# A change to a kernel

A Trainium2 kernel in raw Bass. Each change is traced through the code before it is run; then its result is given, and at the end why.

## The inputs

From the reference program:

~~~python
D_MODEL = 1024
BATCH = 1
SEQ = 512
DEPTH = 2
GRID_W = 64
CTX_LEN = 256
HEAD_DIM = 64
ROPE_THETA = 10000.0
Q_BLOCK = 128
EPS = 1e-6
GLA_HEADS = 4
GLA_DK = 32
GLA_DV = 64
GLA_WIDTH = GLA_HEADS * GLA_DV
GLA_GATE_RANK = 16
GLA_GATE_NORM = 16.0
GLA_CHUNK = 64
MLA_HEADS = 6
MLA_NOPE = 64
MLA_ROPE = 32
MLA_V = 64
MLA_Q_LORA = 256
MLA_KV_LORA = 256
MLA_WIDTH = MLA_HEADS * MLA_V
GQA_HEADS = 6
GQA_KV_HEADS = 2
GQA_GROUP = GQA_HEADS // GQA_KV_HEADS
GQA_WIDTH = GQA_HEADS * HEAD_DIM
D_MIX = GLA_WIDTH + MLA_WIDTH + GQA_WIDTH
GLA_COLS = (GLA_HEADS * GLA_DK, GLA_HEADS * GLA_DK, GLA_WIDTH, GLA_WIDTH, 2 * GLA_GATE_RANK)
MLA_COLS = (MLA_Q_LORA, MLA_KV_LORA, MLA_ROPE, MLA_WIDTH)
GQA_COLS = (GQA_HEADS * HEAD_DIM, GQA_KV_HEADS * HEAD_DIM, GQA_KV_HEADS * HEAD_DIM, GQA_WIDTH)
IN_COLS = GLA_COLS + MLA_COLS + GQA_COLS
D_IN = sum(IN_COLS)
kernel_name = 'hybrid_gla_mla_gqa_diffusion_trunk'
_drawn_inputs = setup_inputs
def setup_inputs(seed: int = 0) -> dict:
    key = jax.random.key(seed)
    ks = jax.random.split(key, 24)
    f32 = jnp.float32
    L = DEPTH
    def nrm(k, shape, s):
        return jax.random.normal(k, shape, f32) * s
    def gain(k, shape):
        return 1.0 + 0.02 * jax.random.normal(k, shape, f32)
    return {
        'x': nrm(ks[0], (BATCH, SEQ, D_MODEL), 1.0),
        'c': nrm(ks[1], (BATCH, D_MODEL), 1.0),
        'ctx': nrm(ks[2], (BATCH, CTX_LEN, D_MODEL), 1.0),
        'c_ctx': nrm(ks[3], (D_MODEL,), 1.0),
        'norm_w': gain(ks[4], (L, D_MODEL)),
        'w_mod': nrm(ks[5], (L, D_MODEL, 3 * D_MODEL), D_MODEL ** -0.5),
        'b_mod': nrm(ks[6], (L, 3 * D_MODEL), 0.01),
        'w_in': nrm(ks[7], (L, D_MODEL, D_IN), D_MODEL ** -0.5),
        'gla_w_a_fwd': nrm(ks[8], (L, GLA_GATE_RANK, GLA_HEADS * GLA_DK), GLA_GATE_RANK ** -0.5),
        'gla_b_a_fwd': nrm(ks[9], (L, GLA_HEADS * GLA_DK), 0.1),
        'gla_w_a_bwd': nrm(ks[10], (L, GLA_GATE_RANK, GLA_HEADS * GLA_DK), GLA_GATE_RANK ** -0.5),
        'gla_b_a_bwd': nrm(ks[11], (L, GLA_HEADS * GLA_DK), 0.1),
        'gla_norm_w': gain(ks[12], (L, GLA_DV)),
        'mla_q_norm_w': gain(ks[13], (L, MLA_Q_LORA)),
        'mla_w_uq': nrm(ks[14], (L, MLA_Q_LORA, MLA_HEADS * (MLA_NOPE + MLA_ROPE)), MLA_Q_LORA ** -0.5),
        'mla_kv_norm_w': gain(ks[15], (L, MLA_KV_LORA)),
        'mla_w_ukv': nrm(ks[16], (L, MLA_KV_LORA, MLA_HEADS * (MLA_NOPE + MLA_V)), MLA_KV_LORA ** -0.5),
        'gqa_q_norm_w': gain(ks[17], (L, HEAD_DIM)),
        'gqa_k_norm_w': gain(ks[18], (L, HEAD_DIM)),
        'w_out': nrm(ks[19], (L, D_MIX, D_MODEL), D_MIX ** -0.5),
        'final_norm_w': gain(ks[20], (D_MODEL,)),
    }
def setup_inputs(seed=0):
    import zlib
    import numpy as np
    out = dict(_drawn_inputs(seed))
    spreads = {}
    factors = {'norm_w': 4.242,
     'b_mod': 3.903,
     'gla_b_a_fwd': 3.726,
     'gla_b_a_bwd': 4.498,
     'gla_norm_w': 8.0,
     'mla_q_norm_w': 8.0,
     'mla_kv_norm_w': 8.0,
     'gqa_q_norm_w': 8.0,
     'gqa_k_norm_w': 8.0,
     'final_norm_w': 2.947}
    for name, (base, spread) in spreads.items():
        noise = np.random.default_rng([zlib.crc32(name.encode()), seed]).standard_normal(out[name].shape)
        drawn = base * np.exp(spread * noise) if base else spread * noise
        out[name] = jnp.asarray(drawn.astype(out[name].dtype))
    for name, factor in factors.items():
        out[name] = (out[name] * factor).astype(out[name].dtype)
    return out
~~~

## The kernel

This version passes the check below. Parts that the changes do not touch are left out, as marked.

~~~python
from contextlib import ExitStack
import numpy as np
import concourse.bass as bass
from concourse import mybir
ALU = mybir.AluOpType
ACT = mybir.ActivationFunctionType
F32 = mybir.dt.float32
F32R = mybir.dt.float32r
BF16 = mybir.dt.bfloat16
I32 = mybir.dt.int32
AX = mybir.AxisListType.X
P = 128
DEPTH = 2
D = 1024
KD = D // P
NC_TOK, NL_TOK = 256, 512
T = NC_TOK + NL_TOK
TILES = T // P
CTX, LAT = (0, NC_TOK), (NC_TOK, NL_TOK)
# ... lines 20 to 22 left out
MLA_H, NOPE, ROPE, LORA = 6, 64, 32, 256
# ... lines 24 to 84 left out
class Tally:
    def __init__(self, before=None):
        self.before = before
# ... lines 88 to 90 left out
    def sem(self, stage):
        if stage not in self.sems:
            self.sems[stage] = self.ctx.enter_context(self.nc.semaphore(stage))
            self.count[stage] = 0
        return self.sems[stage]
    def up(self, stage, *step, by=1):
        s = self.sem(stage)
        self.count[stage] += by
        self.mark[(stage, step)] = self.count[stage]
        return s, by
    def dma(self, stage, *step):
        return self.up(stage, *step, by=16)
    def at(self, stage, *step):
        return self.sem(stage), self.before.mark[(stage, step)] if self.before else 1
    def let_go(self, group, stage, *step):
        self.freed.setdefault(group, []).append((stage, step))
    def bank(self, group):
        return self.before.order.index(group) % RING if self.before else 0
def build(nc, tally, a, out):
    up, dma, at, let_go = tally.up, tally.dma, tally.at, tally.let_go
    with ExitStack() as ctx:
        tally.ctx, tally.nc = ctx, nc
        def sb(name, shape, dt=F32):
            return ctx.enter_context(nc.sbuf_tensor(name, shape, dt))
        def twice(name, shape):
            with nc.sbuf_tensor(name + "_parts", shape, F32R) as parts:
                pass
            return sb(name, shape), parts
        banks = [ctx.enter_context(nc.psum_tensor(f"bank{i}", [P, 512], F32)) for i in range(RING)]
        pv_banks = [ctx.enter_context(nc.psum_tensor(f"pv{i}", [P, 512], F32)) for i in range(2)]
        def ps(*group):
            return banks[tally.bank(group)]
# ... lines 123 to 129 stand in the diff
              for o in (3072, 2048)]
        qbd = [hA[:, 4096 + 512 * d:4608 + 512 * d].rearrange("p (h t) -> p h t", h=4) for d in range(2)]
        Sbd = [hA[:, 5120 + 512 * d:5632 + 512 * d].rearrange("p (c h v) -> p c h v", c=2, h=4)
               for d in range(2)]
        W, w_lo = twice("W", [P, 2, KD, 512])
        XA = sb("XA", [P, TILES * D])
        X = XA[:].rearrange("p (t n) -> p t n", t=TILES)
        Ef = [XA[:, d * T:(d + 1) * T] for d in range(2)]
        ki = [XA[:, (2 + d) * T:(3 + d) * T] for d in range(2)]
        qd = [XA[:, (4 + d) * T:(5 + d) * T] for d in range(2)]
        kd = [XA[:, (6 + d) * T:(7 + d) * T] for d in range(2)]
# ... lines 141 to 143 left out
        YA, y_lo = twice("YA", [P, KD * T])
        xn = YA[:].rearrange("p (t n) -> p t n", t=TILES)
        Y = YA[:].rearrange("p (k t) -> p k t", k=KD)
        glaqk, glaqk_parts = twice("glaqk", [P, 2, T])
        small = sb("small", [P, T])
        cqkv = sb("cqkv", [P, 4, T])
        CQ = cqkv[:].rearrange("p f t -> p (f t)")
        gate = CQ[:, 0:2048].rearrange("p (s n) -> p s n", s=2)
        fnw = CQ[:, 2048:3072]
        gqk, gqk_parts = twice("gqk", [P, 4, T])
        glav, glav_parts = twice("glav", [P, TILES, 256])
# ... lines 155 to 160 stand in the diff
        tz = sb("tz", [P, 2, 512])
        rt = sb("rt", [P, 2, 512])
        cumA = sb("cumA", [P, 2 * T])
        cum = [cumA[:, d * T:(d + 1) * T] for d in range(2)]
        brow = cumA[:, 0:1024].rearrange("p (b n) -> p b n", b=2)
        modrow = cumA[:, 1024:1536]
        w_units = W[:].rearrange("p a k n -> p (a k n)").rearrange("p (b s k n) -> p b s k n", b=2, s=4, k=KD)
# ... lines 168 to 174 stand in the diff
        sel = con[:, C_SEL:C_SEL + 256].rearrange("p (s n) -> p s n", s=2)
        mask = [con[:, c:c + P].bitcast(I32) for c in (C_MF, C_MB)]
        headed = con[:, C_BD:C_BD + GLA_H]
        cosg, sing, tabm = (con[:, c:c + 512] for c in (C_COSG, C_SING, C_TABM))
        ones = sb("ones", [P, P])
        keep = sb("keep", [P, T], BF16)
        eps = sb("eps", [P, 1])
        vec = rt[0:V_ROWS, 0, 0:P]
        vt = sb("vt", [P, V_ROWS])
        vth = sb("vth", [P, V_ROWS])
        ct = sb("ct", [P, 2, 16])
        sc = sb("sc", [P, KD, 32])
        modc = sb("modc", [P, 16, 2])
        mA = sb("mA", [P, KD, 2])
        mB = sb("mB", [P, KD, 2])
        ssx = sb("ssx", [P, TILES])
        rx = sb("rx", [P, TILES])
        dec = sb("dec", [P, 2, NCHUNK])
        on = sq[:, 0, :].rearrange("p (b c) -> p b c", b=2)
        sqo = sq[:, 1, 0:256]
        ss4 = sb("ss4", [P, 2, 4])
# ... lines 196 to 201 stand in the diff
        y_hi, y_lo = (e[:].rearrange("p (k t) -> p k t", k=KD) for e in (y_hi, y_lo))
        h_hi = y_hi
        h_lo = [h_low[:, k, :] for k in range(5)] + [rounded[:, k, :] for k in range(2)] + [y_lo[:, KD - 1, :]]
# ... lines 205 to 209 left out
        heads = list(range(MLA_H + GQA_H))
        def qbs(l):
            return ([(0, 256, 256)] if l < DEPTH - 1 else []) + [(256, 512, T)]
# ... lines 213 to 217 left out
        def lat_of(l):
            return slice(NC_TOK, T) if l == DEPTH - 1 else slice(0, T)
# ... lines 220 to 225 left out
        def prob_reader(l, slot):
            per = sum(nk // P for _, _, nk in qbs(l))
# ... lines 228 to 235 left out
        def _(sp):
            def block_dma(i):
# ... lines 238 to 240 left out
                if i in AFTER_IN:
                    sp.wait_ge(*at("filled", "F", AFTER_IN[i], "z7", LAT))
# ... lines 243 to 245 left out
                sp.dma_start(dst, src[:, :, 512 * b:512 * b + 512]).then_inc(*dma(stage, i))
            def unit_dma(l, u):
# ... lines 248 to 254 left out
                for o, c, n in cols:
                    sp.dma_start(w_units[:, 0, slot, :, o:o + n], src[:, :, c:c + n])\
                        .then_inc(*dma(f"w_unit{slot}", l, u))
            def rows(r, n, src):
                sp.dma_start(vec[r:r + n, :], src).then_inc(*dma("vec_in"))
# ... lines 260 to 268 left out
            for r, name in ((V_GN, "gla_norm_w"), (V_QN, "gqa_q_norm_w"), (V_KN, "gqa_k_norm_w")):
                for half in range(2):
                    sp.dma_start(vec[r:r + 2, half * 64:half * 64 + 64], a[name]).then_inc(*dma("vec_in"))
            sp.dma_start(con[:, C_ID:C_ID + P], a["consts"][:, C_ID:C_ID + P]).then_inc(*dma("ident_in"))
            for t in range(TILES):
                src = a["ctx"][0, t * P:(t + 1) * P, :] if t < 2 else a["x"][0, (t - 2) * P:(t - 1) * P, :]
                sp.dma_start(X[:, t, :], src).then_inc(*dma("x_in", 0))
            for i in range(1, 4):
                block_dma(i)
            sp.dma_start(con[:, P:C_END], a["consts"][:, P:C_END]).then_inc(*dma("con_in"))
# ... lines 279 to 284 left out
        def _(pool):
# ... lines 286 to 289 left out
            pool.memset(vg[:, :, :, 64:128], 1.0).then_inc(*up("pool_init"))
            pool.memset(wa[:], 0.0).then_inc(*up("pool_init", "wa"))
            pool.wait_ge(*at("pool_init", "keep1"))
# ... lines 293 to 304 stand in the diff
                    pool.wait_ge(*at("filled", "ga", l - 1, 1, LAT))
                    pool.wait_ge(*at("filled", "sc", l - 1, heads[-1], 256, TILES - 1))
                pool.dma_start(wa[0:RANK, 0, :], a["gla_w_a_fwd"][l]).then_inc(*dma("wa_in", l))
                pool.dma_start(wa[RANK:2 * RANK, 1, :], a["gla_w_a_bwd"][l]).then_inc(*dma("wa_in", l))
# ... lines 309 to 316 stand in the diff
                for h in range(2):
                    w = w_units[:, 0, 0].rearrange("p k (g b s j) -> p k g b s j", g=4, b=2, s=2)
                    pool.tensor_copy(w[:, :, 3, :, 1 - h, :], w[:, :, 2, :, h, :]).then_inc(*up("swap_kr", l))
                pool.wait_ge(*at("wu_in", l))
# ... lines 321 to 323 left out
                pool.wait_ge(*at("filled", "F", l, "z7", LAT))
                pool.memset(hA[:, 2048:4096], 0.0).then_inc(*up("bd_zero", l))
                def head_ones(b):
                    pool.wait_ge(*at("bd_zero", l))
                    pool.memset(kh[b][96:97, :], 1.0).then_inc(*up("kh_ones", l, b))
                    pool.wait_ge(*at("kr_rope", l))
                    pool.wait_ge(*at("kh_ones", l, b))
                    pool.tensor_copy(kh[b][64:96, :], small[64:96, :]).then_inc(*up("kh_rope", l, b))
                head_ones(0)
                round_k(l, 0)
# ... lines 334 to 341 left out
                            .then_inc(*up("Sbd", l, t, d))
                pool.wait_ge(*at("filled", "o", l, TILES - 1))
                pool.wait_ge(*at("round_k", l, 0))
# ... lines 345 to 354 stand in the diff
                    for s in range(2):
                        pool.dma_start(brow[s:s + 1, b, :], a["b_mod"][l:l + 1, 2048 + 512 * b:2560 + 512 * b])\
# ... lines 357 to 363 stand in the diff
                        pool.wait_ge(*at("k_pad", l, 0, 1))
                    pool.memset(k_low[g][64:96, :].bitcast(F32), 0.0).then_inc(*up("k_pad", l, g, 0))
                    pool.memset(k_low[g][96:97, :].bitcast(F32), 1.0).then_inc(*up("k_pad", l, g, 1))
                pool.wait_ge(*at("k_pad", l, 1, 1))
                for b in range(2):
                    pool.wait_ge(*at("filled", "sc", l, MLA_H + b - 2, 256, TILES - 1))
# ... lines 370 to 377 left out
                pool.wait_ge(*at("pv_filled", l, MLA_H - 1, 256))
                if l == 0:
                    for t in range(TILES):
                        src = a["ctx"][0, t * P:(t + 1) * P, :] if t < 2 else a["x"][0, (t - 2) * P:(t - 1) * P, :]
                        pool.dma_start(X[:, t, :], src).then_inc(*dma("x_back", l))
                else:
                    pool.wait_ge(*at("x_saved", l - 1))
                    for t in range(2, TILES):
                        pool.dma_start(X[:, t, :], x_dram[(t - 2) * P:(t - 1) * P, :]).then_inc(*dma("x_back", l))
                if l == DEPTH - 1:
                    pool.dma_start(fnw, a["final_norm_w"].partition_broadcast(P)).then_inc(*dma("fnw_in"))
                if l < DEPTH - 1:
                    layer_weights(l + 1)
                    for t in range(2, TILES):
                        pool.wait_ge(*at("resid", l, t, 1))
                        pool.dma_start(x_dram[(t - 2) * P:(t - 1) * P, :], X[:, t, :]).then_inc(*dma("x_saved", l))
            for t in range(2, TILES):
                pool.wait_ge(*at("final", t))
                pool.dma_start(out[0, (t - 2) * P:(t - 1) * P, :], X[:, t, :]).then_inc(*dma("stored"))
            pool.wait_ge(*at("stored"))
        @block.scalar
        def _(act):
# ... lines 400 to 402 left out
            def mod_rows(l, b):
                if b < 4:
# ... lines 405 to 407 left out
                    act.activation(modrow, ps("mod", l, b)[:], ACT.Copy).then_inc(*up("modrow", l, b))
                    let_go(("mod", l, b), "modrow", l, b)
                else:
                    for s in range(2):
                        act.wait_ge(*at("filled", "gate", l, b - 4, s))
                        act.activation(gate[:, s, 512 * (b - 4):512 * (b - 3)], ps("gate", l, b - 4, s)[:],
                                       ACT.Copy).then_inc(*up("gate_row", l, b - 4, s))
# ... lines 415 to 440 left out
            for l in range(DEPTH):
# ... lines 442 to 448 left out
                def unit_high(u):
# ... lines 450 to 455 left out
                    act.activation(w_unit_parts[:, 1, slot], w_units[:, 0, slot], ACT.Copy).then_inc(*up("w_high", l, u))
# ... lines 457 to 469 left out
                for item in SEQ:
# ... lines 471 to 492 left out
                    elif item == "ga":
                        for d in range(2):
# ... lines 495 to 499 left out
                            act.wait_ge(*at("g_abs", l, d, LAT))
# ... lines 501 to 537 left out
                    elif item == "kdT":
                        for d in range(2):
                            for half in range(2):
                                act.wait_ge(*at("filled", "kdT", l, d, half))
                                act.wait_ge(*at("gla_factors", l, d))
                                act.activation(kdtok[d][:, 3 * half:3 * half + 3, :],
                                               ps("kdT", l, d, half)[:, 0:384].rearrange("p (t c) -> p t c", t=3),
                                               ACT.Copy).then_inc(*up("kdtok", l, d, half))
                                let_go(("kdT", l, d, half), "kdtok", l, d, half)
                act.preload_act_table_set("natural_log_exp_and_others")
                def o_out(t):
# ... lines 549 to 551 left out
                    act.activation(on[:, t % 2, :], ps("o", l, t)[:, 0:256], ACT.Copy).then_inc(*up("o_copy", l, t))
                    let_go(("o", l, t), "o_copy", l, t)
# ... lines 554 to 559 left out
                def head_in(h):
# ... lines 561 to 563 left out
                    for c in chunks_of("q", l):
                        act.wait_ge(*at("filled", "qp", l, h, c))
                        r = 64 if c == LAT else 96
                        act.activation(qh[b][0:r, c[0]:sum(c)], ps("qp", l, h, c)[0:r, 0:c[1]], ACT.Copy)\
# ... lines 568 to 584 stand in the diff
                        act.activation(k_twice[r][0:64, :], gqk[64 * r:64 * r + 64, 3, :], ACT.Copy)\
                            .then_inc(*up("k_once", l, r))
                    if part == 0:
                        act.wait_ge(*at("gqa_rope", l, 3))
                        act.wait_ge(*at("filled", "sc", l, h - 2, 256, TILES - 1))
                        if g % 2 == 0:
                            if g:
                                act.wait_ge(*at("q_low", l, h - 1))
                            act.activation(rounded[:, 0, lat], gqk[:, g // 2, lat], ACT.Copy)\
                                .then_inc(*up("q_rounded", l, g // 2))
                        act.activation(q_high[b][0:64, lat], src, ACT.Copy).then_inc(*up("q_high", l, h))
                    if part == 2:
                        act.activation(q_both[b][0:64, lat], src, ACT.Copy).then_inc(*up("q_both", l, h))
                def round_q(h):
                    if h >= 1:
                        act.wait_ge(*at("filled", "mx", l, h - 1, 256, TILES - 1, 1))
                    act.wait_ge(*at("q_in", l, h, LAT))
                    act.wait_ge(*at("q_rope", l, h))
                    act.activation(qr[:, lat_of(l)], qh[h % 2][0:96, lat_of(l)], ACT.Copy)\
                        .then_inc(*up("round_q", l, h))
                def recip(h, q0, nq):
# ... lines 606 to 610 left out
                    act.activation(rd[r:r + 64, 0:nq], pv[s:s + 64, 0:nq], ACT.Ln).then_inc(*up("den_ln", l, h, q0))
                    act.wait_ge(*at("den_ln", l, h, q0))
                    act.activation(rd[r:r + 64, 0:nq], rd[r:r + 64, 0:nq], ACT.Exp, scale=-1.0)\
                        .then_inc(*up("recip", l, h, q0))
                    recips.append((l, h, q0))
                def w_high(n, ks):
                    i = W_POS[("out", l, n)]
                    for k in ks:
# ... lines 619 to 628 left out
                        act.activation(w_hi[n][k], W[:, i % 2, k, :], ACT.Copy).then_inc(*up("w_hi", l, n, k))
                def y_high(ks):
                    for k in ks:
                        act.activation(y_hi[:, k, lat_of(l)], Y[:, k, lat_of(l)], ACT.Copy)\
                            .then_inc(*up("y_hi", l, k))
                def neg_max(h):
# ... lines 635 to 641 stand in the diff
                round_q(0)
                for t in out_tiles(l):
                    o_out(t)
# ... lines 645 to 647 left out
                for h in heads:
                    todo = [(q0, nq, kt) for q0, nq, nk in qbs(l) for kt in range(nk // P)]
                    more = h + 1 < len(heads)
                    if more:
                        if h == 0:
                            act.wait_ge(*at("filled", "o", l, TILES - 1))
                        if h + 1 < MLA_H:
# ... lines 655 to 657 left out
                    for j, (q0, nq, kt) in enumerate(todo):
# ... lines 659 to 661 left out
                        act.activation(prob[slot % 4][:, 0:nq], ps("sc", l, h, q0, kt)[:, 0:nq], ACT.Exp,
                                       scale=MLA_SCALE if h < MLA_H else GQA_SCALE)\
                            .then_inc(*up("prob", l, slot))
                        let_go(("sc", l, h, q0, kt), "prob", l, slot)
# ... lines 666 to 668 left out
                        if j == 0 and h + 1 < MLA_H:
                            round_q(h + 1)
                        if j < 2 and more and h + 1 >= MLA_H:
                            gqa_in(h + 1, j + 1)
                        m = mod_of_head(l, h)
                        if m and m[2] < 4 and j == MAX_FROM[l] - 2:
# ... lines 675 to 681 stand in the diff
                            act.wait_ge(*at("y_attn", l, MLA_H - 1, 256))
                            act.wait_ge(*at("y_gla", l, TILES - 1))
                            y_high((0, 1))
# ... lines 685 to 699 left out
        def _(dve):
            dve.wait_ge(*at("filled", "vec"))
            dve.tensor_copy(vt[:], ps("vec")[:, 0:V_ROWS]).then_inc(*up("vec_turned"))
            let_go(("vec",), "vec_turned")
# ... lines 704 to 738 left out
                        dve.wait_ge(*at("filled", "out", l - 1, out_tiles(l - 1)[-1], 1))
# ... lines 740 to 750 left out
            for l in range(DEPTH):
# ... lines 752 to 767 left out
                for item in SEQ:
                    for u in units_split_at(item):
                        unit_low(u)
                    if item == "small":
                        dve.wait_ge(*at("act_proj", l, "small", LAT))
# ... lines 773 to 798 left out
                    elif item[:3] == "tok":
                        for t in [int(item[3])]:
                            dve.wait_ge(*at("glav", l, t))
                            src = ps("tok", l, t)[:, 256:384].rearrange("p (g v) -> p g v", g=2)
                            for half in range(2):
                                dve.tensor_copy(vg[:, t, :, 128 * half:128 * half + 64], src)\
                                    .then_inc(*up("vg", l, t, half))
                            let_go(("tok", l, t), "vg", l, t, 1)
                    elif item == "ga":
                        for d in range(2):
# ... lines 809 to 816 left out
                            dve.wait_ge(*at("g_min", l, d, LAT))
# ... lines 818 to 832 left out
                    elif item == "glamul":
                        dve.wait_ge(*at("act_proj", l, "glaq", LAT))
                        dve.wait_ge(*at("act_proj", l, "glak", LAT))
                        for d in range(2):
# ... lines 837 to 840 left out
                            dve.tensor_copy(dec[:, d, :], Ef[d][:, e:T:CHUNK]).then_inc(*up("gla_dec", l, d))
# ... lines 842 to 863 left out
                    elif item[:4] == "rope":
# ... lines 865 to 871 left out
                        dve.wait_ge(*at("gqa_norm", l, i, LAT))
# ... lines 873 to 890 left out
                def a_in(t, d):
                    dve.wait_ge(*at("filled", "F", l, "z7", LAT))
# ... lines 893 to 929 left out
                def mla_v():
                    dve.wait_ge(*at("vm_ones", l))
                    for t in range(TILES):
                        dve.wait_ge(*at("filled", "vp", l, t))
                        src = ps("vp", l, t)[:, 0:384].rearrange("p (r e v) -> p r e v", r=3, e=2)
# ... lines 935 to 937 left out
                        let_go(("vp", l, t), "vm", l, t, 1)
                def q_rope(h):
                    p = ps("qp", l, h, LAT)
                    dve.wait_ge(*at("q_in", l, h, LAT))
# ... lines 942 to 949 left out
                    let_go(("qp", l, h, LAT), "q_mul", l, h, 1)
# ... lines 951 to 953 left out
                    dve.tensor_tensor(qh[h % 2][64:96, 256:T], rt[64:96, 0, :], rt[64:96, 1, :], ALU.add)\
                        .then_inc(*up("q_rope", l, h))
                def low_parts(h):
                    g, lat = h - MLA_H, lat_of(l)
                    row = 64 * (g % 2)
# ... lines 959 to 965 stand in the diff
                                          rounded[64 * r:64 * r + 64, 1, :].bitcast(F32), ALU.subtract)\
                            .then_inc(*up("k_low", l, r))
# ... lines 968 to 972 left out
                def maxima(h):
                    if h >= 2:
                        dve.wait_ge(*at("filled", "nm", l, h - 2, 256))
                    elif l:
                        dve.wait_ge(*at("filled", "nm", l - 1, 10 + h, 256))
                    for q0, nq, nk in qbs(l):
                        for t in range(q0 // P, (q0 + nq) // P):
                            if q0 == 0:
                                dve.wait_ge(*at("filled", "mx", l, h, q0, t, 0))
                                dve.tensor_reduce(nmx[:, h % 2, t:t + 1], ps("mx", l, h, q0, t, 0)[:, 0:256], AX,
                                                  ALU.max, negate=True).then_inc(*up("part_max", l, h, q0, t, 0))
                                let_go(("mx", l, h, q0, t, 0), "part_max", l, h, q0, t, 0)
                                continue
                            for half in range(2):
                                dve.wait_ge(*at("filled", "mx", l, h, q0, t, half))
                                if h and t == 2 and not half:
                                    dve.wait_ge(*at("neg_max", l, h - 1))
                                dve.tensor_reduce(mxp[:, t, half:half + 1], ps("mx", l, h, q0, t, half)[:, 0:384],
                                                  AX, ALU.max).then_inc(*up("part_max", l, h, q0, t, half))
                                let_go(("mx", l, h, q0, t, half), "part_max", l, h, q0, t, half)
                    dve.wait_ge(*at("part_max", l, h, 256, TILES - 1, 1))
                    dve.tensor_reduce(nmx[:, h % 2, 2:TILES], mxp[:, 2:TILES, :], AX, ALU.max, negate=True)\
                        .then_inc(*up("neg_max", l, h))
                last_y = [None]
                def normalise(h, q0, nq):
# ... lines 998 to 1009 left out
                    dve.tensor_tensor(y, un[r:r + 64, 0:nq], y, ALU.mult).then_inc(*up("y_attn", l, h, q0))
# ... lines 1011 to 1087 left out
        def _(pe):
# ... lines 1089 to 1095 left out
            def close(mm, *group):
                mm.then_inc(*up("filled", *group))
# ... lines 1098 to 1107 left out
            def mod(l, b):
# ... lines 1109 to 1111 left out
                for r in range(2):
                    for j in range(4):
                        k = 4 * r + j
                        mm = pe.matmul(p[32 * j:32 * j + 32, :], sc[:, k, :], W[:, i % 2, k, :], start=(r == 0),
# ... lines 1116 to 1118 left out
            def mod_turn(l, b):
                if b < 4:
                    q = open_("modT", l, b)
                    pe.wait_ge(*at("modrow", l, b))
                    for f in range(4):
                        mm = pe.transpose(q[:, P * f:P * f + P], modrow[:, P * f:P * f + P], ident)
# ... lines 1125 to 1134 left out
            for l in range(DEPTH):
                for k in range(KD):
                    for part, tiles in ((0, (0, 1)), (1, (2, 3, 4, 5))):
                        p = open_("xT", l, k, part)
                        for j, t in enumerate(tiles):
                            pe.wait_ge(*at("xhat", l, t))
                            mm = pe.transpose(p[:, P * j:P * j + P], xn[:, t, P * k:P * k + P], ident)
                        close(mm, "xT", l, k, part)
                for item in SEQ:
                    if item[:3] == "tok":
                        for t in [int(item[3])]:
# ... lines 1146 to 1151 left out
                            for k in range(KD):
                                pe.matmul(o, h_hi[:, k, tok], high[:, :, k, :], start=(k == 0), stop=False)
                                pe.matmul(o, h_hi[:, k, tok], low[:, :, k, :], start=False, stop=False)
                                mm = pe.matmul(o, h_lo[k][:, tok], high[:, :, k, :], start=False, stop=(k == KD - 1))
                            close(mm, "tok", l, t)
                    elif item in UNIT_OF:
# ... lines 1158 to 1160 left out
                        for c in chunks_of(item, l):
                            p = open_("F", l, item, c)
                            for k in range(KD):
# ... lines 1164 to 1167 left out
                                mm = pe.matmul(p[:, 0:c[1]], high[:, k, :], h_lo[k][:, toks], start=False,
                                               stop=(k == KD - 1))
                            close(mm, "F", l, item, c)
                    elif item == "ga":
                        pe.wait_ge(*at("wa_in", l))
                        pe.wait_ge(*at("act_proj", l, "small", LAT))
# ... lines 1174 to 1178 left out
                    elif item[:2] == "ss":
                        j = int(item[2])
                        for c in norm_chunk(item, "q" if j == 0 else "kv", l):
                            p = open_("ss", l, j, c)
                            pe.wait_ge(*at("lora_sq", l, j, c))
                            for f in range(2):
                                mm = pe.matmul(p[:, 0:c[1]], ones[:], sq[:, f, 0:c[1]], start=(f == 0), stop=(f == 1))
                            close(mm, "ss", l, j, c)
                    elif item[:3] == "gss":
                        i = int(item[3])
                        for c in norm_chunk(item, ("gq0", "gq1", "gq2", "gk")[i], l):
                            p = open_("gss", l, i, c)
                            pe.wait_ge(*at("gqa_sq", l, i, c))
                            half = gss_order(l).index((i, c)) % 2
                            close(pe.matmul(p[:, 0:c[1]], blk, sq[:, half, 0:c[1]], start=True, stop=True),
                                  "gss", l, i, c)
                    elif item[:4] == "rope":
                        i = int(item[4])
                        p = open_("rope", l, i)
                        pe.wait_ge(*at("gqa_norm", l, i, LAT))
                        close(pe.matmul(p[:], perm, gqk[:, i, 256:T], start=True, stop=True), "rope", l, i)
                    elif item == "kdT":
                        for d in range(2):
                            pe.wait_ge(*at("gla_kd", l, d))
                            for half in range(2):
                                p = open_("kdT", l, d, half)
                                for j in range(3):
                                    t = 3 * half + j
                                    mm = pe.transpose(p[:, P * j:P * j + P], kd[d][:, t * P:t * P + P], ident)
                                close(mm, "kdT", l, d, half)
                    elif item[:2] == "ds":
                        pe.wait_ge(*at("glav", l, TILES - 1))
                        for d in [int(item[2])]:
                            pe.wait_ge(*at("kdtok", l, d, 1))
                            for par in range(2):
                                p = open_("ds", l, d, par)
                                r = slice(64 * par, 64 * par + 64)
                                for j in range(TILES):
                                    for h in range(GLA_H):
                                        mm = pe.matmul(p[32 * h:32 * h + 32, 64 * j:64 * j + 64],
# ... lines 1219 to 1228 left out
                def gla_o(t):
# ... lines 1230 to 1236 left out
                    for d in range(2):
                        pe.wait_ge(*at("A_masked", l, t, d))
                        for h in range(GLA_H):
                            mm = pe.matmul(p[:, 64 * h:64 * h + 64], Ab[t % 2][d][:, h, :], glav[:, t, 64 * h:64 * h + 64],
                                           start=False, stop=(d == 1), skip_group_check=True)
                    close(mm, "o", l, t)
                def gla_t(t):
                    p = open_("oT", l, t)
                    pe.wait_ge(*at("o_norm", l, t))
                    for f in range(2):
                        mm = pe.transpose(p[:, P * f:P * f + P], on[:, t % 2, P * f:P * f + P], ident)
                    close(mm, "oT", l, t)
                def project_q(h):
                    if h >= MLA_H:
                        return
                    if h == 0:
                        pe.wait_ge(*at("swap_q", l))
                        pe.wait_ge(*at("lora_norm", l, 1, LAT))
                    for c in chunks_of("q", l):
                        p = open_("qp", l, h, c)
                        for f in range(2):
                            mm = pe.matmul(p[:, 0:c[1]], wuq[:, f, h, :], cqkv[:, f, c[0]:sum(c)], start=(f == 0),
# ... lines 1259 to 1270 stand in the diff
                    return [(h, q0, t, half, min(nk, 384)) for q0, nq, nk in qbs(l)
                            for t in range(q0 // P, (q0 + nq) // P) for half in range(-(-nk // 384))]
                def maxes(groups):
                    for h, q0, t, half, n in groups:
                        if h < MLA_H:
                            pe.wait_ge(*at("round_q", l, h))
                            pe.wait_ge(*at("round_k", l, h))
                            q, k = qr, kr
                        else:
                            pe.wait_ge(*at("q_high", l, h))
                            pe.wait_ge(*at("k_once", l, (h - MLA_H) // 3))
                            pe.wait_ge(*at("k_twice", l, (h - MLA_H) // 3))
                            pe.wait_ge(*at("q_pad", l, h % 2))
                            q, k = q_high[h % 2][0:96, :], k_twice[(h - MLA_H) // 3][0:96, :]
                        p = open_("mx", l, h, q0, t, half)
                        close(pe.matmul(p[:, 0:n], q[:, t * P:t * P + P], k[:, n * half:n * half + n],
                                        start=True, stop=True), "mx", l, h, q0, t, half)
                def max_rows(h):
                    pe.wait_ge(*at("neg_max", l, h))
                    for q0, nq, nk in qbs(l):
# ... lines 1291 to 1305 stand in the diff
                pend = []
                def pv(h, q0, nq, kt, nkt, sl):
                    i = pv_index(l, h, q0)
# ... lines 1309 to 1313 left out
                    if h < MLA_H:
                        v = vm[:, kt, h // 2, 64 * e:64 * e + P]
                    else:
                        v = vg[:, kt, (h - MLA_H) // 3, 64 * e:64 * e + P]
# ... lines 1318 to 1320 left out
                    mm = pe.matmul(pv_banks[i % 2][:, 0:nq], v, prob[sl % 4][:, 0:nq], start=(kt == 0),
                                   stop=(kt == nkt - 1))
                    if kt == nkt - 1:
                        mm.then_inc(*up("pv_filled", l, h, q0))
                    else:
                        mm.then_inc(*up("prob_used", l, sl))
# ... lines 1327 to 1343 left out
                for h in heads:
# ... lines 1345 to 1352 left out
                        project_k(h + 1)
                    flush(0)
                    units = [(q0, nq, kt, nk // P) for q0, nq, nk in qbs(l) for kt in range(nk // P)]
# ... lines 1356 to 1362 stand in the diff
                                pe.wait_ge(*at("k_low", l, (h - MLA_H) // 3))
                                pe.wait_ge(*at("k_pad", l, 1, 1))
# ... lines 1365 to 1371 stand in the diff
                            pe.matmul(p[:, 0:nq], k_twice[g][:, keys], q_both[h % 2][:, queries], start=True,
                                      stop=False)
                            mm = pe.matmul(p[:, 0:nq], k_low[g][0:97, keys], q_high[h % 2][0:97, queries],
                                           start=False, stop=True)
                        close(mm, "sc", l, h, q0, kt)
                        pend.append((h, q0, nq, kt, nkt, slot[0]))
# ... lines 1378 to 1388 left out
                for n in range(2):
                    i = W_POS[("out", l, n)]
                    def out_products(p, t, ks):
                        for k in ks:
# ... lines 1393 to 1397 left out
                            mm = pe.matmul(p[:], lo, w_hi[n][k], start=False, stop=(k == KD - 1))
                        return mm
# ... lines 1400 to 1460 left out
~~~

## The check

Each version is built for the chip and then run in the instruction-level simulator with its race detector on. The run must end, and the outputs must be finite and agree with the reference within bounds. A version can fail by a data race, a semaphore race, a deadlock, NaN or inf, wrong values, a read of memory that it has not written, or a refusal by the build. The simulator fills memory that was never written with NaN and refuses most reads of bytes that still belong to an earlier tile.

## Change 1, to the kernel above

~~~diff
--- before.py
+++ after.py
@@ -123,7 +123,6 @@
         hA, y_hi = twice("hA", [P, KD * T])
         hT = hA[:].rearrange("p (k t) -> p k t", k=KD)
         qh = [hA[:, 2 * i * T:(2 * i + 1) * T] for i in range(2)]
-        kh = [hA[:, (2 * i + 1) * T:(2 * i + 2) * T] for i in range(2)]
         prob = [hA[:, 3072 + 512 * i:3584 + 512 * i] for i in range(4)]
         rd, un = hA[:, 5120:5632], hA[:, 5632:6144]
         Ab = [[hA[:, o + 512 * d:o + 512 * d + 512].rearrange("p (h t) -> p h t", h=4) for d in range(2)]
@@ -155,6 +154,7 @@
         vg = sb("vg", [P, TILES, 2, 192])
         wuq, wuq_parts = twice("wuq", [P, 2, MLA_H, 128])
         wukv, wukv_parts = twice("wukv", [P, 2, MLA_H, 128])
+        w_kv = wukv[:].rearrange("p f h c -> p (f h c)").rearrange("p (f s h c) -> p f s h c", f=2, s=2, h=MLA_H)
         wa = sb("wa", [32, 2, P])
         sq, sq_parts = twice("sq", [P, 2, 512])
         rs = sb("rs", [P, 512])
@@ -168,7 +168,7 @@
         w_unit_parts = w_lo[:].rearrange("p a k n -> p (a k n)").rearrange("p (b s k n) -> p b s k n", b=2, s=4, k=KD)
         h_f32 = XA[:].rearrange("p (k t) -> p k t", k=KD)
         rounded = sb("rounded", [P, 2, T], F32R)
-        h_low = sb("h_low", [P, 5, T], F32R)
+        h_low_f32, h_low = twice("h_low", [P, 5, T])
         qr, kr = rounded[0:96, 0, :], rounded[0:96, 1, :]
         con = sb("con", [P, C_END])
         ident, blk, perm = con[:, C_ID:C_ID + P], con[:, C_BLK:C_BLK + P], con[:, C_PERM:C_PERM + P]
@@ -196,6 +196,7 @@
         mxp = sb("mxp", [P, TILES, 2])
         nmx = sb("nmx", [P, 2, TILES])
         x_dram = nc.dram_tensor("x_between_layers", [NL_TOK, D], F32, kind="Internal").ap()
+        kh = [hA[:, T:2 * T], h_low_f32[:, 0, :], hA[:, 3 * T:4 * T]]
         q_both, q_high = ([y_hi[:, (2 * i + o) * T:(2 * i + o + 1) * T] for i in range(2)] for o in range(2))
         k_twice, k_low = ([e[:].rearrange("p f h c -> p (f h c)")[:, o * T:(o + 1) * T]
                            for e in (wuq_parts, wukv_parts)] for o in range(2))
@@ -293,12 +294,12 @@
             pool.memset(keep[:, 0:T:CHUNK], 0.0).then_inc(*up("pool_init", "end"))
             def round_k(l, h):
                 pool.wait_ge(*at("k_in", l, h, LAT))
-                pool.wait_ge(*at("kh_rope", l, h % 2))
+                pool.wait_ge(*at("kh_rope", l, h % 3))
                 if h >= 1:
                     pool.wait_ge(*at("filled", "mx", l, h - 1, 256, TILES - 1, 1))
                 elif l:
                     pool.wait_ge(*at("filled", "out", l - 1, TILES - 1, 1))
-                pool.tensor_copy(kr, kh[h % 2][0:96, :]).then_inc(*up("round_k", l, h))
+                pool.tensor_copy(kr, kh[h % 3][0:96, :]).then_inc(*up("round_k", l, h))
             def layer_weights(l):
                 pool.wait_ge(*at("pool_init", "wa"))
                 if l:
@@ -309,8 +310,9 @@
                 for f in range(2):
                     pool.dma_start(wuq[:, f, :, 0:96], a["mla_w_uq"][l, f * P:(f + 1) * P, :].rearrange(
                         "p (h c) -> p h c", h=MLA_H)).then_inc(*dma("wu_in", l))
-                    pool.dma_start(wukv[:, f, :, :], a["mla_w_ukv"][l, f * P:(f + 1) * P, :].rearrange(
-                        "p (h c) -> p h c", h=MLA_H)).then_inc(*dma("wu_in", l))
+                    for half in range(2):
+                        pool.dma_start(w_kv[:, f, half], a["mla_w_ukv"][l, f * P:(f + 1) * P, :].rearrange(
+                            "p (h s c) -> p s h c", h=MLA_H, s=2)[:, half]).then_inc(*dma("wu_in", l))
             layer_weights(0)
             for l in range(DEPTH):
                 pool.wait_ge(*at("w_unit0", l, 0))
@@ -345,10 +347,11 @@
                 pool.memset(vm[:, :, :, 64:128], 1.0).then_inc(*up("vm_ones", l))
                 pool.wait_ge(*at("vm_ones", l))
                 head_ones(1)
+                head_ones(2)
                 pool.wait_ge(*at("kd_exp", l, 1))
                 if l:
                     pool.wait_ge(*at("modrow_gate", l - 1, 1))
-                pool.wait_ge(*at("kh_rope", l, 1))
+                pool.wait_ge(*at("kh_rope", l, 2))
                 pool.memset(brow, 0.0).then_inc(*up("brow_zero", l))
                 pool.wait_ge(*at("brow_zero", l))
                 for b in range(2):
@@ -357,7 +360,7 @@
                             .then_inc(*dma("brow_in", l))
                 for h in heads[1:MLA_H]:
                     round_k(l, h)
-                pool.wait_ge(*at("filled", "kp", l, MLA_H - 1, LAT))
+                pool.wait_ge(*at("filled", "kp", l, MLA_H - 2, LAT))
                 pool.wait_ge(*at("round_k", l, MLA_H - 1))
                 for g in range(2):
                     if g:
@@ -568,17 +571,19 @@
                             .then_inc(*up("q_in", l, h, c))
                         if c == CTX:
                             let_go(("qp", l, h, c), "q_in", l, h, c)
-                    for c in (CTX, LAT):
+                    for c in (CTX, LAT) if h % 2 == 0 else ():
                         act.wait_ge(*at("filled", "kp", l, h, c))
-                        act.activation(kh[b][0:64, c[0]:sum(c)], ps("kp", l, h, c)[0:64, 0:c[1]], ACT.Copy)\
-                            .then_inc(*up("k_in", l, h, c))
-                        let_go(("kp", l, h, c), "k_in", l, h, c)
+                        for e in range(2):
+                            act.activation(kh[(h + e) % 3][0:64, c[0]:sum(c)],
+                                           ps("kp", l, h, c)[64 * e:64 * e + 64, 0:c[1]], ACT.Copy)\
+                                .then_inc(*up("k_in", l, h + e, c))
+                        let_go(("kp", l, h, c), "k_in", l, h + 1, c)
                 def gqa_in(h, part):
                     g, lat, b = h - MLA_H, lat_of(l), h % 2
                     src = gqk[64 * (g % 2):64 * (g % 2) + 64, g // 2, lat]
                     if part == 1 and g == 0:
                         act.wait_ge(*at("filled", "mx", l, MLA_H - 1, 256, TILES - 1, 1))
-                        act.wait_ge(*at("filled", "kp", l, MLA_H - 1, LAT))
+                        act.wait_ge(*at("filled", "kp", l, MLA_H - 2, LAT))
                         act.activation(rounded[:, 1, :], gqk[:, 3, :], ACT.Copy).then_inc(*up("k_high", l))
                     if part == 1 and g < 2:
                         r = g
@@ -635,7 +640,7 @@
                     for q0, nq, nk in qbs(l):
                         act.wait_ge(*at("filled", "nm", l, h, q0))
                         queries = (qh if h < MLA_H else q_high)[h % 2]
-                        act.activation(queries[96:97, q0:q0 + nq], ps("nm", l, h, q0)[96:97, 0:nq], ACT.Copy)\
+                        act.activation(queries[96:97, q0:q0 + nq], ps("nm", l, h, q0)[0:1, 0:nq], ACT.Copy)\
                             .then_inc(*up("nm_row", l, h, q0))
                         let_go(("nm", l, h, q0), "nm_row", l, h, q0)
                 head_in(0)
@@ -675,7 +680,7 @@
                             mod_rows(*m[1:])
                         if m and m[2] >= 4 and j == MAX_FROM[l] + 1:
                             act.wait_ge(*at("filled", "vp", l, TILES - 1))
-                            act.wait_ge(*at("filled", "kp", l, MLA_H - 1, LAT))
+                            act.wait_ge(*at("filled", "kp", l, MLA_H - 2, LAT))
                             mod_rows(*m[1:])
                         if h == heads[-1] and j == TILES - 1:
                             act.wait_ge(*at("filled", "sc", l, h - 1, 256, TILES - 1))
@@ -959,7 +964,7 @@
                     if g < 2:
                         r = g
                         dve.wait_ge(*at("k_high", l))
-                        dve.wait_ge(*at("filled", "kp", l, MLA_H - 1, LAT))
+                        dve.wait_ge(*at("filled", "kp", l, MLA_H - 2, LAT))
                         dve.tensor_copy(k_twice[r][64:P, :], gqk[64 * r:64 * r + 64, 3, :])\
                             .then_inc(*up("k_twice", l, r))
                         dve.tensor_tensor(k_low[r][0:64, :], gqk[64 * r:64 * r + 64, 3, :],
@@ -1259,12 +1264,12 @@
                                            stop=(f == 1))
                         close(mm, "qp", l, h, c)
                 def project_k(h):
-                    if h >= MLA_H:
+                    if h >= MLA_H or h % 2:
                         return
                     for c in (CTX, LAT):
                         p = open_("kp", l, h, c)
                         for f in range(2):
-                            mm = pe.matmul(p[0:64, 0:c[1]], wukv[:, f, h, 0:64], cqkv[:, 2 + f, c[0]:sum(c)],
+                            mm = pe.matmul(p[:, 0:c[1]], w_kv[:, f, 0, h:h + 2].rearrange("p h c -> p (h c)"), cqkv[:, 2 + f, c[0]:sum(c)],
                                            start=(f == 0), stop=(f == 1))
                         close(mm, "kp", l, h, c)
                 def max_groups(h):
@@ -1291,15 +1296,14 @@
                         p = open_("nm", l, h, q0)
                         for j in range(nq // P):
                             t = q0 // P + j
-                            mm = pe.matmul(p[96:97, P * j:P * j + P], nmx[:, h % 2, t:t + 1], ident, start=True,
-                                           stop=True)
+                            mm = pe.transpose(p[0:1, P * j:P * j + P], nmx[:, h % 2, t:t + 1], ident)
                         close(mm, "nm", l, h, q0)
                 def values(tiles):
                     for t in tiles:
                         p = open_("vp", l, t)
                         for f in range(2):
                             mm = pe.matmul(p[:, 0:384].rearrange("p (h v) -> p h v", h=MLA_H),
-                                           cqkv[:, 2 + f, t * P:t * P + P], wukv[:, f, :, 64:128],
+                                           cqkv[:, 2 + f, t * P:t * P + P], w_kv[:, f, 1],
                                            start=(f == 0), stop=(f == 1))
                         close(mm, "vp", l, t)
                 slot = [0]
@@ -1356,7 +1360,7 @@
                     for j, (q0, nq, kt, nkt) in enumerate(units):
                         if kt == 0:
                             pe.wait_ge(*at("nm_row", l, h, q0))
-                            pe.wait_ge(*at("kh_ones", l, 1))
+                            pe.wait_ge(*at("kh_ones", l, 2))
                             if h >= MLA_H:
                                 pe.wait_ge(*at("q_both", l, h))
                                 pe.wait_ge(*at("q_low", l, h))
@@ -1365,7 +1369,7 @@
                         p = open_("sc", l, h, q0, kt)
                         keys, queries = slice(kt * P, kt * P + P), slice(q0, q0 + nq)
                         if h < MLA_H:
-                            mm = pe.matmul(p[:, 0:nq], kh[h % 2][0:97, keys], qh[h % 2][0:97, queries],
+                            mm = pe.matmul(p[:, 0:nq], kh[h % 3][0:97, keys], qh[h % 2][0:97, queries],
                                            start=True, stop=True)
                         else:
                             g = (h - MLA_H) // 3
~~~

### Trace

1. The hunks in order.
 - `kh` leaves the `hA` group.
 - `w_kv` views `wukv` as (f, s, h, c).
 - `h_low` comes from `twice`, which adds the F32 name `h_low_f32`.
 - `kh` becomes three buffers: `hA[T:2T]`, `h_low_f32` slot 0 and `hA[3T:4T]`.
 - `round_k` uses `h % 3`.
 - The `w_ukv` load becomes two DMAs per f into `w_kv`.
 - `head_ones(2)` is added, and the `kh_rope` wait before `brow` moves to 2.
 - Four waits, on pool, scalar (twice) and vector, move from `kp` head 5 to head 4.
 - `head_in` evacuates `kp` for even heads only, into two buffers.
 - `nm` moves from bank row 96 to row 0 and is made by `pe.transpose`.
 - `project_k` handles a pair of heads with 128 output rows.
 - `values` reads `w_kv[:, f, 1]`.
 - The score matmul waits for `kh_ones` 2 and reads `kh[h % 3]`.

2. Weight layout. `wukv` has 2·6·128 = 1536 elements per partition, and 2·2·6·64 = 1536. The source "(h s c)" with h=6, s=2 gives c=64. Half 0 is the old columns 0:64 of each head (keys) and half 1 is columns 64:128 (values). The destination `w_kv[:, f, half]` is [128, 6, 64], the same shape as the source. For h=4, `w_kv[:, f, 0, 4:6]` merges to 128 contiguous columns, so rows 0:64 of the output are head 4 and rows 64:128 head 5. `w_kv[:, f, 1]` is [128, 6, 64], matching `p[:, 0:384]` as (h v). The layout agrees on all three sides.

3. `wu_in` count. Each layer now has 2 + 4 DMAs, 96 in all. The mark under ("wu_in", l) is the last value, so `pool.wait_ge(*at("wu_in", l))` asks for the full sum of that layer: 96, then 192. Layer 1's loads are issued after that layer-0 wait on the same queue, so they cannot fill layer 0's count.

4. `k_in` count. In `head_in(0)` the increments are (0,CTX)=1, (1,CTX)=2, (0,LAT)=3, (1,LAT)=4. `round_k(0)` waits for 3 and `round_k(1)` for 4; both need CTX and LAT of their head, and the Trainium skill's PSUM page gives ScalarE a strict FIFO. The bank is released by `k_in` of h+1, the second reader. The expression `(CTX, LAT) if h % 2 == 0 else ()` skips odd heads on the scalar side, and `if h >= MLA_H or h % 2: return` skips them on PE. The pairs match: 0, 2, 4.

5. Can a pair overwrite keys still in use? `head_in(2)` runs in scalar iteration h=1 and writes `kh[2]` (head 2) and `kh[0]` (head 3). Head 0 was the last user of `kh[0]`. `head_in(4)` runs at h=3 and writes `kh[1]` (old head 1) and `kh[2]` (old head 2). The protection needed is scores of h-2 filled: head 0 and head 2. Lines 561 to 563, which must hold that wait, are left out. The printed `qh[b]` write in the same function is double-buffered over h % 2 and needs exactly scores of h-2, so the old code's condition also covers the new targets. Head 3 in `kh[0]` is untouched while head 4 loads.

6. Is `h_low` slot 0 free when `head_in(0)` writes `kh[1]`? Its readers are the F and tok matmuls through `h_lo[0]`. `head_in(0)` waits for ("filled","kp",l,0,c), a PE instruction after the whole SEQ loop; matmuls complete in program order per the Trainium skill's tensor page. Pool's rows 64:97 come after `at("filled", "F", l, "z7", LAT)` and the later "o" wait. These rows are disjoint from rows 0:64. Layer 1 rewrites slot 0 after layer 0's attention. Whether left-out lines put `w_hi` in `h_low` is not printed.

7. `kh[2]` is `hA[2304:3072]`, which `bd_zero` and `Ab[1]` (2048:3072) also use. `head_ones(2)` follows `pool.wait_ge(*at("filled", "o", l, TILES - 1))`, the last read of Ab. `head_in(2)` comes after the scores of head 0. Rows 64:96 come from `small`, and row 96 is set to 1.0 before the `kh_ones` 2 wait; `round_k` waits for `kh_rope` of its index, and scores follow `neg_max`, hence `mx`, hence `round_k`. Every one of the 97 rows read has a writer.

8. Alias with the GQA operands. `q_high[0]` is `hA[T:2T]` = `kh[0]`, whose last head is 3; `gqa_in(6)` waits for the scores of head 4. `q_high[1]` is `hA[3T:4T]` = `kh[2]`, whose last head is 5; head 7 waits for the scores of head 5. The q_pad loop waits for `MLA_H + b - 2`, the same heads 4 and 5. Both hold.

9. The weakened waits. The wait on `kp` 5 also covered `qp` 5, which reads `wuq` and `cqkv[:, 0:2]`. Does anything now write these early?
 - `k_once` (over `wuq`): `gqa_in` with g=0 first waits for mx of head 5, which PE issues after `qp` 5. Closed.
 - `k_twice` on vector: `k_high` comes after that same wait. Closed.
 - `k_low` and k_pad write `wukv`: its last readers are `kp` 4 and `vp`. PE uses the values in head 0's `pv`, before `project_k(4)` in iteration 3, and `round_k(5)` adds mx of head 4.
 - `gate` over `cqkv` 0:2048: the old code could only wait for `kp` 5 from scalar head 4 onward, since PE reaches `project_k(5)` in its iteration 4 and needs the earlier probs. At j ≥ 1 of such a head the scores of that head are filled, issued after `project_q(5)`. Closed by PE order.

10. `nm`. `pe.transpose(p[0:1, ...], nmx[:, ..., t:t+1], ident)` takes [128,1] to [1,128], fp32 to fp32, as the PSUM access table permits for transposes. The columns 128·j are disjoint and nothing accumulates. The scalar copy reads row 0 and writes row 96 of the queries. Reader and writer both moved, and both starts are quadrant starts; the value is the same negated maximum.

11. `kp` output: 128 rows by 256 or 512 fp32 fits one 2 KiB bank, with start at f=0 and stop at f=1. The copy from rows 64:128 to rows 0:64 is the same kind of lane move as `k_once` from `gqk`. Bank ring: PE opens fewer groups, each with its release on scalar; no new cycle appears, because `head_ones(2)` waits only for `bd_zero`, `kr_rope` and its own ones.

12. Space: `twice` frees the F32R twin before the F32 tensor of the same size takes its place, so nothing grows.

13. Forecast. The riskiest new access is the write of `kh[0]` for head 3 in `head_in(2)`, closed by the scores of head 0. The moved `kp` waits are closed by mx of head 5 and by PE order. Remaining doubt lies in left-out lines: other users of `h_low` slot 0 and any remaining mark for an odd `kp`. No printed line leads to a failure.

Verdict before the run: it passes the check (chance of passing: 84 in 100).

### Result

The version failed with a data race.

~~~text
RaceCondition: Single-core race (core 0)
WRITE(wuq_parts) without proper synchronization with prior op READ(wuq) which is PE instruction #1601, but this WRITE is only synchronized with PE instructions through #1597.
Prior Instruction I-6837 :  PE Matmult out=[dt.float32@bank0_set:[[512, 128], [1, 512]]] in=[dt.float32@cqkv_set+1024:[[3072, 128], [1, 512]], dt.float32@wuq_set+1408:[[1536, 128], [1, 128]]] start_tensor_calc=False stop_tensor_calc=True tile_size=(128, 128) tile_position=(0, 0)  update:S[filled]++1
Current Instruction I-314 :  PL Memset wait:S[round_k]>=6 out=[dt.float32@wuq_parts_set+99072:[[1536, 32], [1, 768]]] mode=Const constant=0  update:S[k_pad]++1
~~~

## Trying a fix

The read is PE #1601. `wuq` offset 1408 is 768 + 5·128, so it is the f=1 matmul of `qp` head 5; 512 columns make it LAT. The write, I-314, starts at 99072 = 64·1536 + 768: `k_low[0][64:96]`, the upper half of `wuq_parts`, not `wukv` as step 9 has it. Pool's `round_k` 6 rests on `mx` of head 4, and `kp` 4 is older still; both precede `qp` 5, hence the bound #1597. The old wait on `kp` 5 covered `qp` 5; moving it to MLA_H - 2 set off the race. Pool must wait for `qp` 5 LAT, which PE issues after `kp` 4. The gate copy over `cqkv` lost the same cover, so its wait moves too. The other two moved waits follow `mx` of head 5.

~~~diff
--- before.py
+++ after.py
@@ -361,5 +361,5 @@
                 for h in heads[1:MLA_H]:
                     round_k(l, h)
-                pool.wait_ge(*at("filled", "kp", l, MLA_H - 2, LAT))
+                pool.wait_ge(*at("filled", "qp", l, MLA_H - 1, LAT))
                 pool.wait_ge(*at("round_k", l, MLA_H - 1))
                 for g in range(2):
@@ -681,5 +681,5 @@
                         if m and m[2] >= 4 and j == MAX_FROM[l] + 1:
                             act.wait_ge(*at("filled", "vp", l, TILES - 1))
-                            act.wait_ge(*at("filled", "kp", l, MLA_H - 2, LAT))
+                            act.wait_ge(*at("filled", "qp", l, MLA_H - 1, LAT))
                             mod_rows(*m[1:])
                         if h == heads[-1] and j == TILES - 1:
~~~

Waiting for the closing `qp` 5 LAT matmul counts every read of `wuq` by the query projections, and `kp` 4 before it, so `k_pad` follows them all. No increment or space total changes. A new deadlock is unlikely: in the original, `kp` 5 was waited for at both places and likely came after `qp` 5. What remains is a second fault that the first hid, likely in left-out users of `h_low` slot 0 or in layer 1. Chance of passing: 80 in 100.

The patched version passed the check.

The run confirms that Pool's wait on `qp` 5 LAT closes the reported race and that no second fault shows in the simulator; the patched version was not run on a chip. It cures the fault and keeps all else of the change. The moved wait did not set off the race alone: `round_k` of head 5 still waits for `k_in` of head 5, but `head_in(4)` now makes that `k_in`, before the scalar engine waits for `qp` 5. The gate hunk was not tested alone: "lost the same cover" holds for the direct wait only, and whether PE order still covers that copy rests on the left-out `mod_of_head`.

## Why change 1 failed

The rule that decides the case is that a write must be ordered after every read of the bytes it replaces. The architecture page of the Trainium skill calls unsynchronised access to the same memory by independent engines a real hazard.

Before the change, Pool was held behind `qp` 5 in two ways: by its wait on `kp` of head 5, provided that the left-out PE lines issue `qp` 5 first, and by `round_k` of head 5, because the scalar engine waited for `qp` 5 before it made `k_in` of head 5. On a chip, a delayed matmul could read zeros in rows 64 to 95 of the query weights; not run.

The trace in hindsight. Step 9 went wrong. It asked the right question, whether the lost wait had covered `qp` 5, and then closed Pool's case with "`k_low` and k_pad write `wukv`". The comprehension was not expanded there. Its inner list runs over the two buffers and the outer `o` over halves. So only `k_low[1]` lies in `wukv`; `k_once` and `k_twice` likewise touch both buffers.

The same step offered `mx` of head 4 as further cover, but that says nothing of `qp` 5. The scalar case on `wuq` does hold: `mx` of head 5 needs `round_q`, which waits for `q_in` of head 5 and so for `qp` 5. Pool has no such chain. Step 13 repeated the closure as "by mx of head 5 and by PE order". Its "No printed line leads to a failure" is false too: the comprehension and Pool's moved wait are both printed.

To carry over. When a wait moves to an earlier producer because a later one vanished, list every access the old wait covered, by queue order or through another engine's waits, and see what still orders each one. Expand each alias into buffer and column ranges for every writer behind that wait.
